# A change to a kernel

A Trainium2 kernel in raw Bass. Each change is traced through the code before it is run; then its result is given, and at the end why.

## The inputs

From the reference program:

~~~python
D_MODEL = 1024
BATCH = 1
SEQ = 256
DEPTH = 2
DEC_BATCH = 1
DEC_SEQ = 256
PAST_LEN = 128
GRID_W = 64
D_FF = 2816
N_EVEN = (DEPTH + 1) // 2
N_ODD = DEPTH // 2
EPS = 1e-6
POOL_WIDTH = D_MODEL // 2
POOL_GROUPS = 4
POOL_GROUP_W = POOL_WIDTH // POOL_GROUPS
POOL_WINDOWS = (2, 4, 8, 16)
HYENA_WIDTH = D_MODEL // 2
HYENA_BANDS = 16
HYENA_EMB = 1 + 2 * HYENA_BANDS
HYENA_FILTER_HIDDEN = 64
HYENA_SHORT = 3
HYENA_MOD_SHIFT = 0.05
HYENA_DECAY_TARGET = 1e-2
HYENA_FAST_DECAY_PCT = 0.3
HYENA_SLOW_DECAY_PCT = 1.5
AB_IN = POOL_WIDTH + 3 * HYENA_WIDTH
AB_OUT = POOL_WIDTH + HYENA_WIDTH
N_HEADS = 16
HEAD_DIM = D_MODEL // N_HEADS
NA_MAX_ROWS = 8
NA_COLS = 16
kernel_name = "hybrid_pool_hyena_natten_encoder"
~~~

The reference program's inputs, by name, type and shape:

~~~text
x_prompt: float32 [1, 256, 1024]
x_sample: float32 [1, 256, 1024]
norm_g: float32 [2, 3, 1024]
ffn_w_gate: float32 [2, 2, 1024, 2816]
ffn_w_up: float32 [2, 2, 1024, 2816]
ffn_w_down: float32 [2, 2, 2816, 1024]
w_in_ab: float32 [1, 1024, 2048]
pool_w: float32 [1, 4, 128, 128]
pool_scale: float32 [1, 512]
short_w: float32 [1, 3, 1536]
short_b: float32 [1, 1536]
filt_w1: float32 [1, 33, 64]
filt_b1: float32 [1, 64]
filt_w2: float32 [1, 64, 64]
filt_b2: float32 [1, 64]
filt_w3: float32 [1, 64, 64]
filt_b3: float32 [1, 64]
filt_freq: float32 [1, 64]
filt_w_out: float32 [1, 64, 1024]
filt_deltas: float32 [1, 1024]
hyena_bias: float32 [1, 512]
w_out_ab: float32 [1, 1024, 1024]
w_qkv: float32 [1, 1024, 3072]
q_norm_g: float32 [1, 64]
k_norm_g: float32 [1, 64]
rpb: float32 [1, 16, 15, 31]
w_o: float32 [1, 1024, 1024]
~~~

## The kernel

This version passes the check below. Parts that the changes do not touch are left out, as marked.

~~~python
from contextlib import ExitStack
import numpy as np
import concourse.bass as bass
from concourse import mybir
F32 = mybir.dt.float32
F32R = mybir.dt.float32r
ACT = mybir.ActivationFunctionType
ALU = mybir.AluOpType
AX = mybir.AxisListType
P = 128
D = 1024
KD = D // P
FF = 2816
KF = FF // P
SEQ = 256
NSEQ = 2
TOK = NSEQ * SEQ
TT = TOK // P
EPS = 1e-6
HEADS = 16
HD = 64
PAIRS = HEADS // 2
GRID_W = 64
ROWS = SEQ // GRID_W
RPB_R, RPB_C = 15, 31
DR = 2 * ROWS - 1
NA_COLS = 16
WINDOWS = (2, 4, 8, 16)
HW = 512
KH = HW // P
EMB, HID = 33, 64
NFREQ = SEQ
PAD = 8
PROW = SEQ + 2 * PAD
MAGIC = 1.5 * 2.0 ** 23
TWO_PI = 2.0 * np.pi
PI_A = 6.28125
PI_B = float(np.float32(np.round((TWO_PI - PI_A) * 2.0 ** 21) / 2.0 ** 21))
PI_C = float(np.float32(TWO_PI - PI_A - PI_B))
SIN_MAX = 3.1415925
C_ID, C_HEAD, C_EPS, C_T, C_MASK, C_ALL = 0, 128, 130, 131, 133, 197
V_NORM, V_PSCALE, V_SW, V_SB, V_GQ, V_GK, V_B1, V_FREQ, V_ALL = 0, 48, 52, 88, 100, 101, 102, 105, 106
UNIT_CREDIT, EVAC_CREDIT, LOW_CREDIT = 2, 2, 3
SCORE_CREDIT, TURN_CREDIT, VALUE_CREDIT, OUT_CREDIT, COPY_CREDIT, STORE_CREDIT = 4, 2, 2, 1, 1, 16
class Phase:
    def __init__(self, name, iters, slots, ktiles, groups_at):
        self.name, self.iters, self.slots, self.kt, self.groups_at = name, iters, slots, ktiles, groups_at
        self.per = slots
        self.gper = len(groups_at)
    def unit(self, i, j):
        return self.unit0 + self.per * i + j
    def group(self, i, j):
        return self.group0 + self.gper * i + self.groups_at.index(j)
# ... lines 54 to 56 left out
    phases = [up(0), down(0), Phase("w_in", KH, 4, KD, [0, 1, 2, 3]), Phase("w_out", 2, 4, KD, [0, 1, 2, 3]),
              up(1), down(1), up(2), down(2), Phase("qkv", PAIRS, 3, KD, [0, 1, 2]),
              Phase("w_o", 2, 4, KD, [0, 1, 2, 3]), up(3), down(3)]
    unit, group, uses = 0, KD, [0] * 4
    for n, ph in enumerate(phases):
        ph.unit0, ph.group0, ph.uses0 = unit, group, list(uses)
# ... lines 63 to 66 left out
        ph.next = phases[n + 1] if n + 1 < len(phases) else None
    return phases
def build_trunk(nc, a, y_prompt, y_sample):
    phases = plan()
    by = {ph.name: ph for ph in phases}
    NEXT_NORM = {"down0": 1, "w_out": 2, "down1": 3, "down2": 4, "w_o": 5}
    NEXT_NORM["down1"] = 3
    NORM_OF = {"up0": 0, "w_in": 1, "up1": 2, "up2": 3, "qkv": 4, "up3": 5}
# ... lines 75 to 78 left out
    w_in = a["w_in_ab"].rearrange("o (k p) f -> (o p) k f", p=P)
    w_out = a["w_out_ab"].rearrange("o (k p) f -> (o p) k f", p=P)
    w_qkv = a["w_qkv"].rearrange("o (k p) f -> (o p) k f", p=P)
    w_o = a["w_o"].rearrange("o (k p) f -> (o p) k f", p=P)
    bias_dram = nc.dram_tensor("bias_by_column", [GRID_W, HEADS, DR * GRID_W], F32).ap()
    with ExitStack() as ctx:
        def sb(name, shape, dt=F32, where=ctx):
            return where.enter_context(nc.sbuf_tensor(name, shape, dt))
        def sem(name):
            return ctx.enter_context(nc.semaphore(name))
        x = sb("x", [P, KD, TOK])
        xh = sb("xh", [P, KD, TOK], F32R)
        xl = sb("xl", [P, KD, TOK], F32R)
        raw = [sb(f"raw{s}", [P, KF // 2, P]) for s in range(4)]
        wh = [sb(f"wh{s}", [P, KF // 2, P], F32R) for s in range(2)]
        wl = [sb(f"wl{s}", [P, KF // 2, P], F32R) for s in range(2)]
        rbc = sb("rbc", [P, TOK])
        sqacc = sb("sqacc", [P, TOK])
        sqtmp = sb("sqtmp", [P, 2, TOK])
# ... lines 98 to 100 left out
        cst = sb("cst", [P, C_ALL])
        vrow = sb("vrow", [V_ALL, P])
        vec = sb("vec", [P, V_ALL])
# ... lines 104 to 107 left out
        ident = cst[:, C_ID:C_ID + P]
        def region(rows):
            own = ExitStack()
            got = [sb(*r, where=own) for r in rows]
            own.close()
            return got
        hh, hl = region([("hh", [P, KF, TOK], F32R), ("hl", [P, KF, TOK], F32R)])
        (xrow,) = region([("xrow", [P, TT, D])])
        own = ExitStack()
        dft = sb("dft", [P, 2, 2, NFREQ], where=own)
        idft = sb("idft", [P, 4, SEQ], where=own)
        icnt = sb("icnt", [P, 4, SEQ], where=own)
        kf = sb("kf", [P, 2, 2, HW], where=own)
        x0 = sb("x0", [P, KH, TOK], where=own)
# ... lines 122 to 138 left out
            ("wh2", [P, KD, P], F32R), ("wl2", [P, KD, P], F32R), ("qt", [P, TOK]), ("kt", [P, TOK]), ("vt", [P, TOK]),
            ("sqq", [P, TOK]), ("sqk", [P, TOK]), ("vs", [P, TT, P]),
            ("qh", [P, TOK], F32R), ("ql", [P, TOK], F32R), ("kh", [P, TOK], F32R), ("kl", [P, TOK], F32R),
            ("braw", [P, 2, 6 * GRID_W]), ("bmask", [P, 2, 6 * GRID_W]), ("sc", [P, 4, 2, SEQ]), ("pt", [P, 2, 2, SEQ]),
            ("oh", [P, KD, TOK], F32R), ("ol", [P, KD, TOK], F32R), ("rsum", [P, 2, 2]), ("nmax", [P, 2, 2]),
            ("rqk", [P, 2, TT, 2]), ("kwide", [P, TT, P])])
        wh, wl = wh + [wh2], wl + [wl2]
        bank = [ctx.enter_context(nc.psum_tensor(f"bank{b}", [P, TOK], F32)) for b in range(8)]
        raw_in = [sem(f"raw_in{s}") for s in range(4)]
        const_in, vec_in, filt_in, out_in = sem("const_in"), sem("vec_in"), sem("filt_in"), sem("out_in")
        x_in = [sem(f"x_in{s}") for s in range(TT)]
        mix_in, toep_in, braw_in = sem("mix_in"), sem("toep_in"), sem("braw_in")
        high, low, unit_done, evac = sem("high"), sem("low"), sem("unit_done"), sem("evac")
        xh_done, xl_done, sq_done, acc_done = sem("xh_done"), sem("xl_done"), sem("sq_done"), sem("acc_done")
        mean_mm, std_done, rbc_done, mean_of_done = sem("mean_mm"), sem("std_done"), sem("rbc_done"), sem("mean_of_done")
        silu_done, h_done, hh_done, hl_done = sem("silu_done"), sem("h_done"), sem("hh_done"), sem("hl_done")
        vec_mm, vec_done, f_mm, f_step, f_sin = sem("vec_mm"), sem("vec_done"), sem("f_mm"), sem("f_step"), sem("f_sin")
        f_clamp, x_mm, pv_mm = sem("f_clamp"), sem("x_mm"), sem("pv_mm")
# ... lines 157 to 176 left out
        def settle(eng):
            eng.wait_ge(low, LOW_CREDIT)
        def unit_bank(ph, i, j):
            if ph.name == "qkv":
                return (0, 1, 2 if isinstance(i, int) and i == 0 else 0)[j]
            return j // 2 if ph.name.startswith("down") else j
        def unit_source(ph, i, j):
            if ph.name.startswith("up"):
                return (wu if j % 2 else wg)[ffn_of[ph.name], :, :, bass.ds((2 * i + j // 2) * P, P)]
            if ph.name.startswith("down"):
                return wd[ffn_of[ph.name], :, (j % 2) * (KF // 2):(j % 2 + 1) * (KF // 2),
                          bass.ds((2 * i + j // 2) * P, P)]
            if ph.name == "w_in":
                return w_in[:, :, bass.ds((3 - j) * HW + i * P, P)]
            if ph.name == "qkv":
                return w_qkv[:, :, bass.ds(j * D + i * P, P)]
            return (w_out if ph.name == "w_out" else w_o)[:, :, bass.ds((4 * i + j) * P, P)]
        @block.sync
        def _(sp):
            for n in range(4):
                half = slice(n // 2 * (D // 2), (n // 2 + 1) * (D // 2))
                sp.dma_start(xrow[:, n % 2 * 2:n % 2 * 2 + 2, half],
                             (a["x_sample"] if n % 2 else a["x_prompt"])[0].rearrange("(t p) c -> p t c", p=P)[:, :, half])\
                  .then_inc(x_in[n], 16)
            def load(ph, i):
                for j in range(ph.per):
                    sp.wait_ge(low, ph.unit(i, j) - 2 + LOW_CREDIT)
                    sp.dma_start(raw[j][:, 0:ph.kt, :], unit_source(ph, i, j)).then_inc(raw_in[j], 16)
            for ph in phases:
                if ph.name == "w_in":
                    for i in range(ph.iters):
                        load(ph, i)
                else:
                    with sp.Fori(0, ph.iters) as i:
                        load(ph, i)
        def early(ph, i, j):
            return ph.name == "w_o" and isinstance(i, int) and i == 0 and j == 2
        def split_place(ph, i, j):
            return (j if ph.name == "qkv" or early(ph, i, j) else j % 2), j
        def ahead(ph, i, j, last):
            if j + 2 < ph.per:
                return ph, i, j + 2
            if last:
                return (ph.next, 0, j + 2 - ph.per) if ph.next else (None, 0, 0)
            return ph, i + 1, j + 2 - ph.per
        def split_high(act, ph, i, j):
            if ph is None:
                return
            w, r = split_place(ph, i, j)
            act.wait_ge(raw_in[r], 16 * (ph.uses0[r] + 1 + i))
            back = 2 if early(ph, i, j) else 1
            act.wait_ge(unit_done, ph.unit(i, j) - back + UNIT_CREDIT)
            act.activation(wh[w][:, 0:ph.kt, :], raw[r][:, 0:ph.kt, :], ACT.Copy).then_inc(high, 1)
        def split_low(dve, ph, i, j):
            if ph is None:
                return
            w, r = split_place(ph, i, j)
            dve.wait_ge(high, ph.unit(i, j) + 1)
            dve.tensor_tensor(wl[w][:, 0:ph.kt, :], raw[r][:, 0:ph.kt, :], wh[w][:, 0:ph.kt, :].bitcast(F32),
                              ALU.subtract).then_inc(low, 1)
        def chunk_base(norm):
            return KD * norm
        def out_chunk(ph, i, j):
            return 2 * i + j // 2 if ph.name.startswith("down") else 4 * i + j
        def phase_loop(eng, ph, body, after_first=None, first=0):
            if after_first or ph.name in NORM_OF or ph.name == "w_o":
                body(0, False)
                if after_first:
                    after_first()
                first = 1
            if ph.iters - 1 > first:
                with eng.Fori(first, ph.iters - 1) as i:
                    body(i, False)
            body(ph.iters - 1, True)
        @block.scalar
        def _(act):
            col = lambda n: vec[:, bass.ds(n, 1)]
            act.dma_start(cst[:, :], a["c_small"]).then_inc(const_in, 16)
            act.dma_start(vrow[:, :], a["v_params"]).then_inc(vec_in, 16)
            act.dma_start(zT[:, :], a["c_z"]).then_inc(filt_in, 16)
            act.dma_start(fw1[:, :], a["filt_w1"][0]).then_inc(filt_in, 16)
            act.dma_start(fw2[:, :], a["filt_w2"][0]).then_inc(filt_in, 16)
            act.dma_start(fw3[:, :], a["filt_w3"][0]).then_inc(filt_in, 16)
            def residual(ph, i, j, norm):
                d = out_chunk(ph, i, j)
                act.wait_ge(evac, ph.group(i, j) + 1 + EVAC_CREDIT)
                settle(act)
                residual_parts(norm, d, j // 2 % 2 if ph.name.startswith("down") else j % 2)
            def residual_parts(norm, d, parity):
                act.activation(xh[:, bass.ds(d, 1), :], x[:, bass.ds(d, 1), :], ACT.Copy,
                               scale=col(V_NORM + norm * KD + d)).then_inc(xh_done, 1)
                act.activation(sqtmp[:, parity, :], x[:, bass.ds(d, 1), :], ACT.Square).then_inc(sq_done, 1)
            def norm_std(norm):
                act.wait_ge(mean_mm, norm + 1)
                act.activation(rbc[:, :], bank[7][:, :], ACT.Sqrt, bias=cst[:, C_EPS:C_EPS + 1]).then_inc(std_done, 1)
            def evacuate(ph, i, j):
                if ph.name.startswith("up"):
                    f = 2 * i + j // 2
                    g, u = ga[j // 2], ua[j // 2]
                    if j % 2 == 0:
                        act.wait_ge(evac, ph.group(i, j) + 1 + EVAC_CREDIT)
                        act.activation(g[:, :], g[:, :], ACT.Silu).then_inc(silu_done, 1)
                    else:
                        act.wait_ge(h_done, KF * ffn_of[ph.name] + f + 1)
                        settle(act)
                        act.activation(hh[:, bass.ds(f, 1), :], u[:, :], ACT.Copy).then_inc(hh_done, 1)
                elif ph.name in NEXT_NORM:
                    if j in ph.groups_at:
                        residual(ph, i, j, NEXT_NORM[ph.name])
                elif ph.name == "down3":
                    if j in ph.groups_at:
                        s, d = j // 2, out_chunk(ph, i, j)
                        act.wait_ge(y_mm, d + 1)
                        act.wait_ge(y_out[s], 32 * i + STORE_CREDIT)
                        act.activation(ua[s][:, :], bank[2 + s][:, :], ACT.Copy).then_inc(y_copied, 1)
                        act.wait_ge(y_copied, d + 1 + COPY_CREDIT)
                        for n, y in enumerate((y_prompt, y_sample)):
                            act.dma_start(y[0].rearrange("(t p) c -> p t c", p=P)[:, :, bass.ds(d * P, P)],
                                          ua[s][:, n * SEQ:(n + 1) * SEQ].rearrange("p (t c) -> p t c", t=2))\
                               .then_inc(y_out[s], 16)
                elif ph.name == "w_in":
                    if j < 3:
                        at = (2 - j) * KH + i
                        dst = x0[:, bass.ds(i, 1), :] if j == 2 else ua[j][:, :]
                        act.wait_ge(evac, ph.group(i, j) + 1 + EVAC_CREDIT)
                        settle(act)
                        act.activation(dst, ga[j % 2][:, :], ACT.Identity, bias=col(V_SB + at),
                                       scale=col(V_SW + 3 * KH + at)).then_inc(conv_done, 1)
                    else:
                        act.wait_ge(ut_mm, i + 1)
                        settle(act)
                        act.activation(ut[:, :, bass.ds(i * P, P)], bank[7][:, :].rearrange("p (t c) -> p t c", t=TT),
                                       ACT.Copy).then_inc(ut_done, 1)
            for d in range(KD):
                act.wait_ge(evac, d + 1 + EVAC_CREDIT)
                if d >= 2:
                    act.wait_ge(acc_done, d - 1)
                residual_parts(0, d, d % 2)
                if d == 1:
                    split_high(act, phases[0], 0, 0)
                if d == 4:
                    split_high(act, phases[0], 0, 1)
            for r in range(DR):
                src = bass.AP(a["rpb"].tensor, (RPB_R // 2 - ROWS + 1 + r) * RPB_C + RPB_C // 2,
                              [[RPB_R * RPB_C, HEADS], [-1, GRID_W], [1, GRID_W]])
                act.dma_start(bias_dram[:, :, r * GRID_W:(r + 1) * GRID_W].rearrange("q h c -> h q c"), src)\
                   .then_inc(toep_in, 16)
            def attention(p, projects, attends, last):
                ph = by["qkv"]
                if projects:
# ... lines 327 to 335 left out
                    if not attends:
                        norm_std(NORM_OF["qkv"])
                    act.wait_ge(evac, ph.group(p, 0) + 1 + EVAC_CREDIT)
                    act.activation(sqq[:, :], qt[:, :], ACT.Square).then_inc(sqq_done, 1)
                def exps(h):
                    n = 4 * (p - 1) + h
# ... lines 342 to 393 left out
                def body(i, last):
                    for j in range(ph.per):
                        if last and ph.next:
                            evacuate(ph, i, j)
                        if not early(ph, i, j + 2):
                            split_high(act, *ahead(ph, i, j, last))
                        if ph.name in NORM_OF and isinstance(i, int) and i == 0 and j < 2:
                            if j == 0:
                                norm_std(NORM_OF[ph.name])
                            else:
                                evacuate(ph, i, 0)
                                evacuate(ph, i, 1)
                        elif not last or not ph.next:
                            evacuate(ph, i, j)
                return body
            for ph in phases:
# ... lines 410 to 442 left out
                if ph.name == "w_in":
                    for n in range(4):
                        act.wait_ge(kf_mm, n + 1)
                        act.activation(kf[:, n // 2, n % 2, :], bank[4 + n][:, :], ACT.Copy).then_inc(kf_done, 1)
                    for g in range(4):
                        act.wait_ge(mix_mm, g + 1)
                        act.activation(ah[:, g, :], bank[g][:, :], ACT.Copy,
                                       scale=col(V_PSCALE + g)).then_inc(ah_done, 1)
                    for c in range(KH):
                        act.wait_ge(gated, c + 1)
                        act.activation(ah[:, 4 + c, :], x0[:, c, :], ACT.Copy).then_inc(ah_done, 1)
            for s in range(2):
                act.wait_ge(y_out[s], 16 * KD + STORE_CREDIT)
        @block.vector
        def _(dve):
            col = lambda n, rows=P: vec[0:rows, bass.ds(n, 1)]
            dve.memset(sqacc[:, :], 0.0).then_inc(low, LOW_CREDIT)
            dve.memset(mean_of[:, :], 1.0 / D).then_inc(mean_of_done, 1)
            for n, (s, credit) in enumerate(((unit_done, UNIT_CREDIT), (evac, EVAC_CREDIT), (s_used, SCORE_CREDIT),
                                             (t_done, TURN_CREDIT), (pv_mm, VALUE_CREDIT), (ol_done, OUT_CREDIT),
                                             (y_copied, COPY_CREDIT), (y_out[0], STORE_CREDIT), (y_out[1], STORE_CREDIT))):
                dve.memset(sqtmp[:, 0, n:n + 1], 0.0).then_inc(s, credit)
            dve.wait_ge(low, LOW_CREDIT)
            dve.wait_ge(vec_mm, 1)
            dve.tensor_copy(vec[:, :], bank[7][:, 0:V_ALL]).then_inc(vec_done, 1)
            dve.wait_ge(vec_done, 1)
            dve.scalar_tensor_tensor(out=gqk[:, :], in0=vec[:, V_GQ:V_GQ + 1], scalar=HD ** -0.5,
                                     in1=vec[:, V_GK:V_GK + 1], op0=ALU.mult, op1=ALU.mult).then_inc(gqk_done, 1)
            def filter_layer(n):
                s = 6 * n
                dve.wait_ge(f_mm, n + 1)
                dve.tensor_scalar(fa[:, :], bank[6][0:HID, 0:SEQ], col(V_B1 + n, HID), col(V_FREQ, HID),
                                  ALU.add, ALU.mult).then_inc(f_step, 1)
                dve.wait_ge(f_step, s + 1)
                dve.tensor_scalar(fk[:, :], fa[:, :], 1.0 / TWO_PI, MAGIC, ALU.mult, ALU.add).then_inc(f_step, 1)
                dve.wait_ge(f_step, s + 2)
                dve.tensor_scalar(fk[:, :], fk[:, :], MAGIC, None, ALU.subtract).then_inc(f_step, 1)
                for m, part in enumerate((PI_A, PI_B, PI_C)):
                    dve.wait_ge(f_step, s + 3 + m)
                    ins = dve.scalar_tensor_tensor(out=fa[:, :], in0=fk[:, :], scalar=-part, in1=fa[:, :],
                                                   op0=ALU.mult, op1=ALU.add)
                    if m < 2:
                        ins.then_inc(f_step, 1)
                    else:
                        ins.then_inc(f_clamp, 1)
                dve.wait_ge(f_clamp, n + 1)
                dve.tensor_scalar(fa[:, :], fa[:, :], SIN_MAX, -SIN_MAX, ALU.min, ALU.max).then_inc(f_step, 1)
            def part_low(norm, d):
                dve.wait_ge(xh_done, chunk_base(norm) + d + 1)
                dve.scalar_tensor_tensor(out=xl[:, bass.ds(d, 1), :], in0=x[:, bass.ds(d, 1), :],
                                         scalar=col(V_NORM + norm * KD + d), in1=xh[:, bass.ds(d, 1), :].bitcast(F32),
                                         op0=ALU.mult, op1=ALU.subtract).then_inc(xl_done, 1)
            def residual_low(norm, d, parity):
                part_low(norm, d)
                dve.wait_ge(sq_done, chunk_base(norm) + d + 1)
                dve.wait_ge(acc_done, chunk_base(norm) + d)
                dve.tensor_tensor(sqacc[:, :], sqacc[:, :], sqtmp[:, parity, :], ALU.add).then_inc(acc_done, 1)
            def norm_factor(norm):
                dve.wait_ge(std_done, norm + 1)
                dve.reciprocal(rbc[:, :], rbc[:, :]).then_inc(rbc_done, 1)
                dve.wait_ge(rbc_done, 2 * norm + 1)
            def sums_cleared(norm):
                dve.memset(sqacc[:, :], 0.0).then_inc(rbc_done, 1)
                dve.wait_ge(rbc_done, 2 * norm + 2)
# ... lines 507 to 512 left out
            def evacuate(ph, i, j):
                if ph.name.startswith("up"):
                    n, f = KF * ffn_of[ph.name], 2 * i + j // 2
                    g, u = ga[j // 2], ua[j // 2]
                    scaled(ph, i, j, (u if j % 2 else g)[:, :], j)
                    if j % 2:
                        dve.wait_ge(silu_done, n + f + 1)
                        dve.wait_ge(evac, ph.group(i, j) + 1 + EVAC_CREDIT)
                        dve.tensor_tensor(u[:, :], g[:, :], u[:, :], ALU.mult).then_inc(h_done, 1)
                        dve.wait_ge(hh_done, n + f + 1)
                        dve.tensor_tensor(hl[:, bass.ds(f, 1), :], u[:, :], hh[:, bass.ds(f, 1), :].bitcast(F32),
                                          ALU.subtract).then_inc(hl_done, 1)
                elif ph.name == "w_in":
                    if j == 3:
                        scaled(ph, i, j, ppad[:, bass.ds(i, 1), :, PAD:PAD + SEQ].rearrange("p o s t -> p (o s) t"), 3,
                               "p (s t) -> p s t")
                        return
                    n = 3 * i + j
                    src = ga[j % 2]
                    if not isinstance(n, int) or n > 0:
                        dve.wait_ge(tap_done, 2 * n)
                    scaled(ph, i, j, src[:, :], j)
                    dst = x0[:, bass.ds(i, 1), :] if j == 2 else ua[j][:, :]
                    dst = dst.rearrange("p o (s t) -> p (o s) t", s=NSEQ) if j == 2 else dst.rearrange("p (s t) -> p s t", s=NSEQ)
                    src = src[:, :].rearrange("p (s t) -> p s t", s=NSEQ)
                    at = (2 - j) * KH + i
                    dve.wait_ge(conv_done, n + 1)
                    dve.scalar_tensor_tensor(out=dst[:, :, 1:SEQ], in0=src[:, :, 0:SEQ - 1], scalar=col(V_SW + at),
                                             in1=dst[:, :, 1:SEQ], op0=ALU.mult, op1=ALU.add).then_inc(tap_done, 1)
                    dve.wait_ge(tap_done, 2 * n + 1)
                    dve.scalar_tensor_tensor(out=dst[:, :, 0:SEQ - 1], in0=src[:, :, 1:SEQ],
                                             scalar=col(V_SW + 6 * KH + at), in1=dst[:, :, 0:SEQ - 1],
                                             op0=ALU.mult, op1=ALU.add).then_inc(tap_done, 1)
                    if j == 1:
                        dve.wait_ge(tap_done, 2 * n + 2)
                        dve.tensor_tensor(up[:, :], ua[0][:, :], ua[1][:, :], ALU.mult).then_inc(u_done, 1)
                elif j in ph.groups_at:
                    d = out_chunk(ph, i, j)
                    parity = j // 2 % 2 if ph.name.startswith("down") else j % 2
                    factor = 0.5 if ph.name.startswith("down") else 1.0
                    b = unit_bank(ph, i, j)
                    dve.wait_ge(unit_done, ph.unit(i, j) + 1 + UNIT_CREDIT)
                    out = ga[parity][:, :] if ph.name == "down3" else x[:, bass.ds(d, 1), :]
                    dve.scalar_tensor_tensor(out=out, in0=bank[b][:, :], scalar=factor, in1=x[:, bass.ds(d, 1), :],
                                             op0=ALU.mult, op1=ALU.add).then_inc(evac, 1)
                    if ph.name != "down3":
                        residual_low(NEXT_NORM[ph.name], d, parity)
            for d in range(KD):
                dve.wait_ge(x_mm, d + 1)
                dve.tensor_copy(x[:, d, :], bank[d][:, :]).then_inc(evac, 1)
            split_low(dve, phases[0], 0, 0)
            for d in range(KD):
                part_low(0, d)
                if d == 4:
                    split_low(dve, phases[0], 0, 1)
            def attention(p, projects, attends, last):
                ph = by["qkv"]
                def maxima(h):
                    s, a_ = h // 2, h % 2
                    n = 4 * (p - 1) + h
                    dve.wait_ge(s_mm, n + 1)
                    for t in range(2):
                        dve.scalar_tensor_tensor(out=sc[:, h, t, :], in0=bank[4 + h % 2][:, t * SEQ:(t + 1) * SEQ],
                                                 scalar=rqk[:, 0, 2 * s + t, a_:a_ + 1],
                                                 in1=bmask[:, a_, (2 - 2 * t) * GRID_W:(6 - 2 * t) * GRID_W],
                                                 op0=ALU.mult, op1=ALU.add).then_inc(s_used, 1)
                    dve.wait_ge(s_used, 2 * (n + 1) + SCORE_CREDIT)
                    dve.tensor_reduce(nmax[:, h % 2, :], sc[:, h, :, :], AX.X, ALU.max, negate=True)\
                       .then_inc(mx_done, 1)
                def normalise(h):
# ... lines 583 to 586 left out
                    for t in range(2):
                        dve.tensor_scalar(sc[:, h, t, :], sc[:, h, t, :], rsum[:, h % 2, t:t + 1], None,
                                          ALU.mult).then_inc(p_done, 1)
                if projects:
                    if attends:
# ... lines 592 to 629 left out
                if attends:
                    dve.wait_ge(oh_done, p)
                    dve.tensor_tensor(ol[:, bass.ds(p - 1, 1), :], bank[7][:, :],
                                      oh[:, bass.ds(p - 1, 1), :].bitcast(F32), ALU.subtract).then_inc(ol_done, 1)
            def main_body(ph):
                def body(i, last):
                    for j in range(ph.per):
                        if last and ph.next:
                            evacuate(ph, i, j)
                        if not early(ph, i, j + 2):
                            split_low(dve, *ahead(ph, i, j, last))
                        if ph.name in NORM_OF and isinstance(i, int) and i == 0 and j < 2:
                            if j == 0:
                                norm_factor(NORM_OF[ph.name])
                            else:
                                evacuate(ph, i, 0)
                                evacuate(ph, i, 1)
                                sums_cleared(NORM_OF[ph.name])
                        elif not last or not ph.next:
                            evacuate(ph, i, j)
                return body
            for ph in phases:
                if ph.name == "w_in":
                    dve.wait_ge(pad_done, 1)
                if ph.name == "down0":
                    for j in range(4):
                        split_low(dve, *ahead(ph, 0, j, False))
                        evacuate(ph, 0, j)
# ... lines 658 to 713 left out
        def _(pe):
            def three(out, w, k, b, hi, lo, at, start, stop, between=None):
                pe.matmul(out, wh[w][:, k, :], hi[:, at, :], start=start, stop=False)
                if between:
                    pe.wait_ge(*between)
                pe.matmul(out, wh[w][:, k, :], lo[:, at, :], start=False, stop=False)
                return pe.matmul(out, wl[w][:, k, :], hi[:, at, :], start=False, stop=stop)
            def bank_read(ph, i, j):
                at_start = isinstance(i, int) and i == 0 and j < 2
                if ph.name == "w_o" and at_start and j == 0:
                    return evac, ph.group0 + EVAC_CREDIT
                if ph.name == "qkv":
                    look = 1 if j or at_start else 2 if isinstance(i, int) and i == 1 else 0
                    if j == 2 and isinstance(i, int) and i == 0:
                        look = 3
                else:
                    look = 1 if at_start or len(ph.groups_at) == 2 else 3
                return evac, ph.group(i, ph.groups_at[j // 2] if ph.name.startswith("down") else j) - look + EVAC_CREDIT
            def unit(ph, i, j, waits=None, hooks={}, ks=None):
                w = split_place(ph, i, j)[0]
                half = ph.name.startswith("down")
                first = not half or j % 2 == 0
                ends = j in ph.groups_at
                hi, lo = ((hh, hl) if half else (ah, al) if ph.name == "w_out" else (oh, ol) if ph.name == "w_o"
                          else (xh, xl))
                b = unit_bank(ph, i, j)
                ks = ks or range(ph.kt)
                if ks[0] == 0:
                    pe.wait_ge(low, ph.unit(i, j) + 1 + LOW_CREDIT)
                if ks[0] == 0 and first and (ph.name == "qkv" or isinstance(i, int) and i == 0 and j == 0):
                    pe.wait_ge(*bank_read(ph, i, j))
                after = None
                if ph.name != "qkv" and ends:
                    after = bank_read(ph, i + (j + 1) // ph.per, (j + 1) % ph.per)
                for k in ks:
                    if k in hooks:
                        hooks[k]()
                    if waits and waits[k]:
                        pe.wait_ge(*waits[k])
                    last = three(bank[b][:, :], w, k, b, hi, lo, k + (KF // 2 if half and j % 2 else 0),
                                 start=first and k == 0, stop=ends and k == ph.kt - 1,
                                 between=after if k == ph.kt - 1 else None)
                if ks[-1] == ph.kt - 1:
                    last.then_inc(unit_done, 1)
            def norm_mean(norm):
                pe.wait_ge(mean_of_done, 1)
                pe.wait_ge(acc_done, chunk_base(norm) + KD)
                pe.matmul(bank[7][:, :], mean_of[:, :], sqacc[:, :], start=True, stop=True).then_inc(mean_mm, 1)
            pe.wait_ge(const_in, 16)
            pe.wait_ge(vec_in, 16)
            pe.transpose(bank[7][:, 0:V_ALL], vrow[:, :], cst[0:V_ALL, C_ID:C_ID + V_ALL]).then_inc(vec_mm, 1)
            for d in range(KD):
                if d % 4 == 0:
                    pe.wait_ge(x_in[d // 4 * 2], 16)
                    pe.wait_ge(x_in[d // 4 * 2 + 1], 16)
                if d == 7:
                    pe.wait_ge(vec_done, 1)
                for t in range(TT):
                    last = pe.transpose(bank[d][:, t * P:(t + 1) * P], xrow[:, t, d * P:(d + 1) * P], ident)
                last.then_inc(x_mm, 1)
            def filter_layer(n):
                if n == 0:
                    pe.wait_ge(filt_in, 64)
                else:
                    pe.wait_ge(f_sin, n)
                w, z = ((fw1, zT), (fw2, fh), (fw3, fh))[n]
                pe.matmul(bank[6][0:HID, 0:SEQ], w[:, :], z[:, :], start=True, stop=True).then_inc(f_mm, 1)
            def turn_u(i):
                pe.wait_ge(u_done, i + 1)
                if not isinstance(i, int) or i > 0:
                    pe.wait_ge(ut_done, i)
                    pe.wait_ge(filt_done, 4)
                for t in range(TT):
                    last = pe.transpose(bank[7][:, t * P:(t + 1) * P], up[:, t * P:(t + 1) * P], ident)
                last.then_inc(ut_mm, 1)
            def turn_y(d, s):
                pe.wait_ge(evac, by["down3"].group0 + d + 1 + EVAC_CREDIT)
                pe.wait_ge(y_copied, d - 1 + COPY_CREDIT)
                for t in range(TT):
# ... lines 793 to 848 left out
                def first_scores():
                    pe.wait_ge(kl_done, p)
                    pe.wait_ge(ql_done, p)
                    scores(0)
                def second_scores():
                    turn(0)
                    turn(1)
                    scores(1)
                def first_values():
                    pe.wait_ge(vs_done, p)
                    pe.wait_ge(ol_done, p - 1 + OUT_CREDIT)
                    values(p - 1, 0)
                    values(p - 1, 1)
                def second_values(pair):
                    values(pair, 2)
                    values(pair, 3)
                def leftovers():
                    turn_values()
                    if not isinstance(p, int) or p > 1:
                        second_values(p - 2)
# ... lines 869 to 892 left out
            for ph in phases:
# ... lines 894 to 900 left out
                def hooks_at(i, j, name=name):
                    if name == "down0" and isinstance(i, int) and j > 0:
                        return {2: lambda: filter_layer(j - 1)}
                    if name == "down3" and j == 2:
                        return {8: lambda: turn_y(2 * i, 0)}
                    if name == "down3" and j == 0 and not (isinstance(i, int) and i == 0):
                        return {8: lambda: turn_y(2 * i - 1, 1)}
                    return {}
                def first(ph=ph, name=name):
                    if name in NORM_OF:
                        norm = NORM_OF[name]
                        unit(ph, 0, 0, waits=[(xl_done, chunk_base(norm) + k + 1) for k in range(KD)])
                        unit(ph, 0, 1, hooks={1: lambda: norm_mean(norm)})
                        rest = range(2, ph.per)
                    elif name.startswith("down"):
                        done = KF * ffn_of[name]
                        unit(ph, 0, 0, waits=[(hl_done, done + KF - 2)] + [None] * (KF // 2 - 1))
                        unit(ph, 0, 1, waits=[None] * (KF // 2 - 2) + [(hl_done, done + KF - 1), (hl_done, done + KF)],
                             hooks=hooks_at(0, 1))
                        rest = range(2, ph.per)
                    else:
                        if name == "w_o":
                            attention(PAIRS, False, True, False)
                            rest = range(2, ph.per)
                        else:
                            unit(ph, 0, 0, waits=[(al_done, k + 1) for k in range(KD)])
                            rest = range(1, ph.per)
                    for j in rest:
                        unit(ph, 0, j, hooks=hooks_at(0, j))
                    if name == "w_in":
                        turn_u(0)
                        pe.wait_ge(mix_in, 16 * 7)
                        for n in range(4):
                            t, half = n // 2, n % 2
                            if n == 3:
                                pe.wait_ge(ut_done, 1)
                            pe.matmul(bank[4 + n][:, :], h3[:, t * P:(t + 1) * P], fwo[:, half * HW:(half + 1) * HW],
                                      start=True, stop=True).then_inc(filt_mm, 1)
                def body(i, last, ph=ph, name=name):
                    for j in range(ph.per):
                        unit(ph, i, j, hooks=hooks_at(i, j))
                    if name == "w_in":
                        turn_u(i)
                first()
                with pe.Fori(1, ph.iters) as i:
                    body(i, False)
                if name == "down3":
                    turn_y(KD - 1, 1)
                if name == "w_in":
                    pe.wait_ge(filt_done, 8)
# ... lines 951 to 985 left out
        def _(pool):
            pool.wait_ge(low, LOW_CREDIT)
            for d in range(KD):
                pool.wait_ge(sq_done, d + 1)
                if d:
                    pool.wait_ge(acc_done, d)
                pool.tensor_tensor(sqacc[:, :], sqacc[:, :], sqtmp[:, d % 2, :], ALU.add).then_inc(acc_done, 1)
            ph = by["w_in"]
            pool.wait_ge(unit_done, ph.unit0 + UNIT_CREDIT)
            pool.memset(ppad[:, :, :, :], 0.0).then_inc(pad_done, 1)
            pool.wait_ge(mix_in, 16 * 7)
            step = 0
            for g, w in enumerate(WINDOWS):
                if g:
                    pool.wait_ge(pooled, g)
                pool.wait_ge(evac, ph.group(g, 3) + 1 + EVAC_CREDIT)
                src, lo, hi = ppad[:, g, :, :], 0, PROW
                for n in range(g + 1):
                    back, ahead_ = (1, 0) if n == 0 else (2 ** (n - 1), 2 ** (n - 1))
                    lo, hi = lo + back, hi - ahead_
                    dst = win[n % 2]
                    pool.tensor_tensor(dst[:, :, lo:hi], src[:, :, lo - back:hi - back], src[:, :, lo + ahead_:hi + ahead_],
                                       ALU.add).then_inc(win_step, 1)
                    step += 1
                    pool.wait_ge(win_step, step)
                    src = dst
                mid = src[:, :, PAD:PAD + SEQ]
                inside = ppad[:, g, :, PAD:PAD + SEQ]
                pool.tensor_tensor(mid, mid, icnt[:, g:g + 1, :].to_broadcast([P, NSEQ, SEQ]), ALU.mult)\
                    .then_inc(win_step, 1)
                step += 1
                pool.wait_ge(win_step, step)
                pool.tensor_tensor(inside, mid, inside, ALU.subtract).then_inc(pooled, 1)
            for n in range(4):
                s, m = n // 2, n % 2
                part = [ga[0], ua[0]] if n % 2 == 0 else [ga[1], ua[1]]
                pool.wait_ge(prod_done, 4 * (n + 1))
                pool.tensor_tensor(spec[:, s, 0, m, :], spec[:, s, 0, m, :], part[0][:, :], ALU.subtract)\
                    .then_inc(spec_done, 1)
                pool.tensor_tensor(spec[:, s, 1, m, :], spec[:, s, 1, m, :], part[1][:, :], ALU.add)\
                    .then_inc(spec_done, 1)
            def mask(p, attends):
                pool.wait_ge(braw_in, 32 * (p + 1))
                if attends:
                    pool.wait_ge(mx_done, 4 * p)
                pool.tensor_tensor(bmask[:, :, :].rearrange("p h (r c) -> p (h r) c", c=GRID_W),
                                   braw[:, :, :].rearrange("p h (r c) -> p (h r) c", c=GRID_W),
                                   cst[:, C_MASK:C_MASK + GRID_W].unsqueeze(1).to_broadcast([P, 12, GRID_W]), ALU.add)\
                    .then_inc(mask_done, 1)
            def low_parts(p):
                pool.wait_ge(qh_done, p + 1)
                pool.tensor_tensor(ql[:, :], qt[:, :], qh[:, :].bitcast(F32), ALU.subtract).then_inc(ql_done, 1)
                pool.wait_ge(kh_done, p + 1)
                pool.tensor_tensor(kl[:, :], kt[:, :], kh[:, :].bitcast(F32), ALU.subtract).then_inc(kl_done, 1)
            mask(0, False)
            low_parts(0)
            with pool.Fori(1, PAIRS) as p:
                mask(p, True)
                low_parts(p)
# ... lines 1045 to 1069 left out
_INS = ["x_prompt", "x_sample", "norm_g", "ffn_w_gate", "ffn_w_up", "ffn_w_down", "w_in_ab", "pool_w", "pool_scale",
        "short_w", "short_b", "filt_w1", "filt_b1", "filt_w2", "filt_b2", "filt_w3", "filt_b3", "filt_freq",
        "filt_w_out", "filt_deltas", "hyena_bias", "w_out_ab", "w_qkv", "q_norm_g", "k_norm_g", "rpb", "w_o"]
def parameter_rows(g):
    rows = [g["norm_g"].reshape(-1, P), g["pool_scale"].reshape(-1, P), g["short_w"].reshape(-1, P),
            g["short_b"].reshape(-1, P)]
    rows += [np.tile(g[name], (1, 2)) for name in ("q_norm_g", "k_norm_g", "filt_b1", "filt_b2", "filt_b3", "filt_freq")]
    return np.concatenate(rows)
def kernel(**inputs):
# ... lines 1079 to 1084 left out
    args = {name: nc.dram_tensor(f"in_{name}", v.shape, mybir.dt.from_np(v.dtype), kind="ExternalInput").ap()
            for name, v in given.items()}
    outs = [nc.dram_tensor(name, (1, SEQ, D), F32, kind="ExternalOutput").ap() for name in ("y_prompt", "y_sample")]
# ... lines 1088 to 1091 left out
~~~

## The check

Each version is built for the chip and then run in the instruction-level simulator with its race detector on. The run must end, and the outputs must be finite and agree with the reference within bounds. A version can fail by a data race, a semaphore race, a deadlock, NaN or inf, wrong values, a read of memory that it has not written, or a refusal by the build. The simulator fills memory that was never written with NaN and refuses most reads of bytes that still belong to an earlier tile.

## Change 1, to the kernel above

~~~diff
--- before.py
+++ after.py
@@ -112,7 +112,8 @@
             own.close()
             return got
         hh, hl = region([("hh", [P, KF, TOK], F32R), ("hl", [P, KF, TOK], F32R)])
-        (xrow,) = region([("xrow", [P, TT, D])])
+        xrow, wh_c, wl_c, wh_d, wl_d = region([("xrow", [P, TT, D]), ("wh_c", [P, KD, P], F32R), ("wl_c", [P, KD, P], F32R),
+                                               ("wh_d", [P, KD, P], F32R), ("wl_d", [P, KD, P], F32R)])
         own = ExitStack()
         dft = sb("dft", [P, 2, 2, NFREQ], where=own)
         idft = sb("idft", [P, 4, SEQ], where=own)
@@ -142,9 +143,10 @@
             ("braw", [P, 2, 6 * GRID_W]), ("bmask", [P, 2, 6 * GRID_W]), ("sc", [P, 4, 2, SEQ]), ("pt", [P, 2, 2, SEQ]),
             ("oh", [P, KD, TOK], F32R), ("ol", [P, KD, TOK], F32R), ("rsum", [P, 2, 2]), ("nmax", [P, 2, 2]),
             ("rqk", [P, 2, TT, 2]), ("kwide", [P, TT, P])])
-        wh, wl = wh + [wh2], wl + [wl2]
+        wh, wl = wh + [wh2, wh_c, wh_d], wl + [wl2, wl_c, wl_d]
         bank = [ctx.enter_context(nc.psum_tensor(f"bank{b}", [P, TOK], F32)) for b in range(8)]
         raw_in = [sem(f"raw_in{s}") for s in range(4)]
+        ident_in = sem("ident_in")
         const_in, vec_in, filt_in, out_in = sem("const_in"), sem("vec_in"), sem("filt_in"), sem("out_in")
         x_in = [sem(f"x_in{s}") for s in range(TT)]
         mix_in, toep_in, braw_in = sem("mix_in"), sem("toep_in"), sem("braw_in")
@@ -193,17 +195,21 @@
             return (w_out if ph.name == "w_out" else w_o)[:, :, bass.ds((4 * i + j) * P, P)]
         @block.sync
         def _(sp):
-            for n in range(4):
-                half = slice(n // 2 * (D // 2), (n // 2 + 1) * (D // 2))
-                sp.dma_start(xrow[:, n % 2 * 2:n % 2 * 2 + 2, half],
-                             (a["x_sample"] if n % 2 else a["x_prompt"])[0].rearrange("(t p) c -> p t c", p=P)[:, :, half])\
-                  .then_inc(x_in[n], 16)
             def load(ph, i):
                 for j in range(ph.per):
                     sp.wait_ge(low, ph.unit(i, j) - 2 + LOW_CREDIT)
                     sp.dma_start(raw[j][:, 0:ph.kt, :], unit_source(ph, i, j)).then_inc(raw_in[j], 16)
+            for n in range(4):
+                cols = slice(n * 2 * P, (n + 1) * 2 * P)
+                for s, src in enumerate((a["x_prompt"], a["x_sample"])):
+                    sp.dma_start(xrow[:, 2 * s:2 * s + 2, cols], src[0].rearrange("(t p) c -> p t c", p=P)[:, :, cols])\
+                      .then_inc(x_in[n], 16)
+                sp.dma_start(raw[n][:, 0:KD, :], unit_source(phases[0], 0, n)).then_inc(raw_in[n], 16)
             for ph in phases:
-                if ph.name == "w_in":
+                if ph.name == "up0":
+                    with sp.Fori(1, ph.iters) as i:
+                        load(ph, i)
+                elif ph.name == "w_in":
                     for i in range(ph.iters):
                         load(ph, i)
                 else:
@@ -211,7 +217,11 @@
                         load(ph, i)
         def early(ph, i, j):
             return ph.name == "w_o" and isinstance(i, int) and i == 0 and j == 2
+        def opens(ph, i):
+            return ph.name == "up0" and isinstance(i, int) and i == 0
         def split_place(ph, i, j):
+            if opens(ph, i) and j > 1:
+                return j + 1, j
             return (j if ph.name == "qkv" or early(ph, i, j) else j % 2), j
         def ahead(ph, i, j, last):
             if j + 2 < ph.per:
@@ -224,8 +234,9 @@
                 return
             w, r = split_place(ph, i, j)
             act.wait_ge(raw_in[r], 16 * (ph.uses0[r] + 1 + i))
-            back = 2 if early(ph, i, j) else 1
-            act.wait_ge(unit_done, ph.unit(i, j) - back + UNIT_CREDIT)
+            if not opens(ph, i):
+                back = 3 if ph.name == "up0" and isinstance(i, int) and i == 1 else 2 if early(ph, i, j) else 1
+                act.wait_ge(unit_done, ph.unit(i, j) - back + UNIT_CREDIT)
             act.activation(wh[w][:, 0:ph.kt, :], raw[r][:, 0:ph.kt, :], ACT.Copy).then_inc(high, 1)
         def split_low(dve, ph, i, j):
             if ph is None:
@@ -239,7 +250,9 @@
         def out_chunk(ph, i, j):
             return 2 * i + j // 2 if ph.name.startswith("down") else 4 * i + j
         def phase_loop(eng, ph, body, after_first=None, first=0):
-            if after_first or ph.name in NORM_OF or ph.name == "w_o":
+            if ph.name == "up0":
+                first = 1
+            elif after_first or ph.name in NORM_OF or ph.name == "w_o":
                 body(0, False)
                 if after_first:
                     after_first()
@@ -251,8 +264,9 @@
         @block.scalar
         def _(act):
             col = lambda n: vec[:, bass.ds(n, 1)]
-            act.dma_start(cst[:, :], a["c_small"]).then_inc(const_in, 16)
+            act.dma_start(ident, a["c_small"][:, C_ID:C_ID + P]).then_inc(ident_in, 16)
             act.dma_start(vrow[:, :], a["v_params"]).then_inc(vec_in, 16)
+            act.dma_start(cst[:, P:C_ALL], a["c_small"][:, P:C_ALL]).then_inc(const_in, 16)
             act.dma_start(zT[:, :], a["c_z"]).then_inc(filt_in, 16)
             act.dma_start(fw1[:, :], a["filt_w1"][0]).then_inc(filt_in, 16)
             act.dma_start(fw2[:, :], a["filt_w2"][0]).then_inc(filt_in, 16)
@@ -307,15 +321,25 @@
                         settle(act)
                         act.activation(ut[:, :, bass.ds(i * P, P)], bank[7][:, :].rearrange("p (t c) -> p t c", t=TT),
                                        ACT.Copy).then_inc(ut_done, 1)
+            act.wait_ge(vec_done, 1)
             for d in range(KD):
-                act.wait_ge(evac, d + 1 + EVAC_CREDIT)
-                if d >= 2:
-                    act.wait_ge(acc_done, d - 1)
-                residual_parts(0, d, d % 2)
-                if d == 1:
-                    split_high(act, phases[0], 0, 0)
-                if d == 4:
-                    split_high(act, phases[0], 0, 1)
+                act.wait_ge(x_mm, d + 1)
+                act.activation(xh[:, d, :], bank[4 + d % 4][:, :], ACT.Copy, scale=col(V_NORM + d)).then_inc(xh_done, 1)
+                if d % 2:
+                    split_high(act, phases[0], 0, d // 2)
+                    for e in (d - 1, d):
+                        act.wait_ge(evac, e + 1 + EVAC_CREDIT)
+                        if e >= 2:
+                            act.wait_ge(acc_done, e - 1)
+                        act.activation(sqtmp[:, e % 2, :], x[:, e, :], ACT.Square).then_inc(sq_done, 1)
+            split_high(act, phases[0], 1, 0)
+            act.wait_ge(const_in, 16)
+            norm_std(0)
+            evacuate(phases[0], 0, 0)
+            split_high(act, phases[0], 1, 1)
+            evacuate(phases[0], 0, 1)
+            evacuate(phases[0], 0, 2)
+            evacuate(phases[0], 0, 3)
             for r in range(DR):
                 src = bass.AP(a["rpb"].tensor, (RPB_R // 2 - ROWS + 1 + r) * RPB_C + RPB_C // 2,
                               [[RPB_R * RPB_C, HEADS], [-1, GRID_W], [1, GRID_W]])
@@ -464,7 +488,7 @@
                 dve.memset(sqtmp[:, 0, n:n + 1], 0.0).then_inc(s, credit)
             dve.wait_ge(low, LOW_CREDIT)
             dve.wait_ge(vec_mm, 1)
-            dve.tensor_copy(vec[:, :], bank[7][:, 0:V_ALL]).then_inc(vec_done, 1)
+            dve.tensor_copy(vec[:, :], bank[0][:, 0:V_ALL]).then_inc(vec_done, 1)
             dve.wait_ge(vec_done, 1)
             dve.scalar_tensor_tensor(out=gqk[:, :], in0=vec[:, V_GQ:V_GQ + 1], scalar=HD ** -0.5,
                                      in1=vec[:, V_GK:V_GK + 1], op0=ALU.mult, op1=ALU.mult).then_inc(gqk_done, 1)
@@ -557,14 +581,15 @@
                                              op0=ALU.mult, op1=ALU.add).then_inc(evac, 1)
                     if ph.name != "down3":
                         residual_low(NEXT_NORM[ph.name], d, parity)
-            for d in range(KD):
-                dve.wait_ge(x_mm, d + 1)
-                dve.tensor_copy(x[:, d, :], bank[d][:, :]).then_inc(evac, 1)
-            split_low(dve, phases[0], 0, 0)
-            for d in range(KD):
-                part_low(0, d)
-                if d == 4:
-                    split_low(dve, phases[0], 0, 1)
+            for d in range(0, KD, 2):
+                for e in (d, d + 1):
+                    dve.wait_ge(xh_done, e + 1)
+                    dve.scalar_tensor_tensor(out=xl[:, e, :], in0=bank[4 + e % 4][:, :], scalar=col(V_NORM + e),
+                                             in1=xh[:, e, :].bitcast(F32), op0=ALU.mult, op1=ALU.subtract)\
+                       .then_inc(xl_done, 1)
+                for e in (d, d + 1):
+                    dve.tensor_copy(x[:, e, :], bank[4 + e % 4][:, :]).then_inc(evac, 1)
+                split_low(dve, phases[0], 0, d // 2)
             def attention(p, projects, attends, last):
                 ph = by["qkv"]
                 def maxima(h):
@@ -648,6 +673,14 @@
                         elif not last or not ph.next:
                             evacuate(ph, i, j)
                 return body
+            norm_factor(0)
+            evacuate(phases[0], 0, 0)
+            split_low(dve, phases[0], 1, 0)
+            evacuate(phases[0], 0, 1)
+            sums_cleared(0)
+            split_low(dve, phases[0], 1, 1)
+            evacuate(phases[0], 0, 2)
+            evacuate(phases[0], 0, 3)
             for ph in phases:
                 if ph.name == "w_in":
                     dve.wait_ge(pad_done, 1)
@@ -759,18 +792,47 @@
                 pe.wait_ge(mean_of_done, 1)
                 pe.wait_ge(acc_done, chunk_base(norm) + KD)
                 pe.matmul(bank[7][:, :], mean_of[:, :], sqacc[:, :], start=True, stop=True).then_inc(mean_mm, 1)
-            pe.wait_ge(const_in, 16)
-            pe.wait_ge(vec_in, 16)
-            pe.transpose(bank[7][:, 0:V_ALL], vrow[:, :], cst[0:V_ALL, C_ID:C_ID + V_ALL]).then_inc(vec_mm, 1)
-            for d in range(KD):
-                if d % 4 == 0:
-                    pe.wait_ge(x_in[d // 4 * 2], 16)
-                    pe.wait_ge(x_in[d // 4 * 2 + 1], 16)
-                if d == 7:
-                    pe.wait_ge(vec_done, 1)
-                for t in range(TT):
-                    last = pe.transpose(bank[d][:, t * P:(t + 1) * P], xrow[:, t, d * P:(d + 1) * P], ident)
-                last.then_inc(x_mm, 1)
+            def opening():
+                ph = phases[0]
+                pe.wait_ge(ident_in, 16)
+                pe.wait_ge(vec_in, 16)
+                pe.transpose(bank[0][:, 0:V_ALL], vrow[:, :], cst[0:V_ALL, C_ID:C_ID + V_ALL]).then_inc(vec_mm, 1)
+                def turn_x(n):
+                    pe.wait_ge(x_in[n], 32)
+                    for d in (2 * n, 2 * n + 1):
+                        if d >= 4:
+                            pe.wait_ge(evac, d - 3 + EVAC_CREDIT)
+                        for t in range(TT):
+                            last = pe.transpose(bank[4 + d % 4][:, t * P:(t + 1) * P], xrow[:, t, d * P:(d + 1) * P], ident)
+                        last.then_inc(x_mm, 1)
+                def tiles(j, ks):
+                    w = split_place(ph, 0, j)[0]
+                    for k in ks:
+                        if k == 0:
+                            pe.wait_ge(low, ph.unit(0, j) + 1 + LOW_CREDIT)
+                        pe.wait_ge(xl_done, k + 1)
+                        after = bank_read(ph, 1, 0) if j == 3 and k == KD - 1 else None
+                        last = three(bank[j][:, :], w, k, j, xh, xl, k, start=k == 0, stop=k == KD - 1, between=after)
+                        if k == KD - 1:
+                            last.then_inc(unit_done, 1)
+                turn_x(0)
+                pe.wait_ge(vec_done, 1)
+                tiles(0, range(0, 2))
+                turn_x(1)
+                tiles(0, range(2, 4))
+                tiles(1, range(0, 4))
+                turn_x(2)
+                for j in range(2):
+                    tiles(j, range(4, 6))
+                turn_x(3)
+                tiles(2, range(0, 6))
+                for j in range(3):
+                    tiles(j, range(6, 8))
+                tiles(3, range(0, 4))
+                pe.wait_ge(const_in, 16)
+                norm_mean(0)
+                tiles(3, range(4, 8))
+            opening()
             def filter_layer(n):
                 if n == 0:
                     pe.wait_ge(filt_in, 64)
@@ -941,7 +1003,8 @@
                         unit(ph, i, j, hooks=hooks_at(i, j))
                     if name == "w_in":
                         turn_u(i)
-                first()
+                if name != "up0":
+                    first()
                 with pe.Fori(1, ph.iters) as i:
                     body(i, False)
                 if name == "down3":
~~~

### Trace

1. The diff, in order.
- Region: `wh_c`, `wl_c`, `wh_d` and `wl_d` join `xrow`, over `hh`/`hl`. They become entries 3 and 4 of `wh` and `wl`.
- New semaphore `ident_in`.
- SP: eight x loads, two per `x_in[n]`, with the four up0 trip-0 weight loads between them. up0's loop starts at 1.
- `opens`/`split_place`: up0 trip 0 with j 2, 3 uses entries 3, 4. `split_high` skips its `unit_done` wait there and uses back 3 at i = 1.
- `phase_loop`: up0 starts at 1.
- ACT: the constants load is split; `xh` is made from banks 4–7; up0 trip 0 is written out.
- DVE: `vec` comes from bank 0, `xl` from PSUM; up0 trip 0 is written out.
- PE: `opening()` interleaves transposes and units 0–3; `first()` is skipped for up0.

2. Memory. `hh` is 22·512·4 = 45056 bytes and `hl` the same. `xrow` is 4·1024·4 = 16384, and the four new tensors are 4096 each, ending at 32768. The region stays smaller than `hh`+`hl`, so no space is added.
Aliasing: `hh[f]` covers bytes 2048f onward. f = 0..7 lies on `xrow`, 8–9 on `wh_c`, 10–11 on `wl_c`, 12–13 on `wh_d`, 14–15 on `wl_d`.
Can `hh[0]` overwrite `xrow` while it is being transposed? ACT has passed `act.wait_ge(x_mm, d + 1)` with d = 7, so every transpose is complete.
Can `hh[8]` hit unit 2's weights? It is written in trip 4, after ACT waits for `h_done` of a later unit, which DVE raises after that unit. Matmuls complete in program order, so units 2 and 3 are over.

3. Loads. `x_in[n]` gets 16 from each of two DMAs, and PE waits for 32, the full sum, so neither can stand in for the other.
Columns `n*2*P:(n+1)*2*P` hold chunks 2n and 2n+1, matching `turn_x(n)`.
`raw[n]` is loaded once with no wait and is new memory. Trip 1 reloads `raw[0]` after `low` ≥ 4−2+3, that is two real `split_low`s. Unit 0's split has then been read by ACT (through `high`) and DVE. For j = 3 it is `low` ≥ 5+3, which needs unit 4's split.

4. Constants. `ident` is columns 0–127. The `vrow` transpose needs `cst[0:106, 0:106]`, all inside it, and PE waits for `ident_in` and `vec_in`. EPS is column 130, in the second DMA. ACT executes `act.wait_ge(const_in, 16)` before `norm_std(0)`, and PE waits for it before `norm_mean(0)`. Pool's mask columns are read after Pool waits for later `evac` values, which follow PE's work and hence that wait.

5. PSUM. `vec` is in bank 0. Does `tiles(0, ...)` overwrite it too early? `pe.wait_ge(vec_done, 1)` stands between.
Chunks 0–3 go to fresh banks 4–7. Chunk 4 returns to bank 4 after `evac` ≥ 1+2. `evac` 1 is the DVE copy of chunk 0; DVE is strict FIFO and read the bank for `xl[0]` earlier, after `xh_done` ≥ 1, so ACT's read is over too. Chunk 7 waits for `evac` ≥ 4+2, the copy of chunk 3.
Bank collision between ACT and DVE: ACT reads bank 4+d%4 before `xh_done` d+1, and DVE reads it only after. ACT at chunk 4 needs `x_mm` 5, hence chunk 0 evacuated; ACT at chunk 5 likewise needs chunk 1. No bank is shared at one time.
`norm_mean(0)` writes bank 7: it waits for `acc_done` ≥ 8, which needs `sq_done` 8, which needs `evac` 8. Chunk 7 is read out.

6. First reads. `xh[:, d, :]` uses `vec` on ACT after `act.wait_ge(vec_done, 1)`. `xl` takes one PSUM tensor and one SBUF tensor plus a pointer scalar, legal for VectorE. The value x·g − xh equals the old `part_low`. PE reads chunk k after `xl_done` ≥ k+1, which implies `xh_done`. Squares of chunk e wait for `evac` e+1 and, from e = 2, `acc_done` ≥ e−1; chunk 2 reuses `sqtmp[0]` after chunk 0 was added.

7. Units. For j = 2, `split_high`, `split_low` and `tiles` all take entry 3; for j = 3, entry 4. Each bank gets k = 0..7 once:
- unit 0 in 0–1, 2–3, 4–5, 6–7;
- unit 1 in 0–3, 4–5, 6–7;
- unit 2 in 0–5, 6–7;
- unit 3 in 0–3, 4–7.

start is at k = 0 and stop at 7. Open groups lie in different banks, so by the Trainium skill's PSUM page their zero regions do not meet. `unit_done` rises in the order 0, 1, 2, 3.

8. Is there a cycle? PE `tiles(0, 0..1)` needs `low` 1 and `xl` 2. ACT: xh0, xh1, split 0. DVE: xl0, xl1, copies 0 and 1, split 0. Of the x transposes, only `turn_x(0)` is required.
Middle: `turn_x(2)` needs `evac` 1 and 2 (real), given. `tiles(0/1, 4..5)` need `xl` 6, which needs ACT chunks 4 and 5 after squares 2 and 3. Those need `evac` 4 and `acc_done` 2, and Pool supplies the latter from squares 0 and 1.
`tiles(2)` needs real `low` 3: DVE's d = 4 pass, ACT's split 2 after xh5. That is available after `turn_x(2)`. `tiles(3)` needs split 3, after xh7.

9. The end of the opening. The last tile has `between` = `bank_read(ph, 1, 0)`: group 8+4, look 3, so real `evac` ≥ 9, the evacuation of unit 0. Can that depend on PE's later work? DVE needs `std_done` 1, ACT needs `mean_mm` 1, and `norm_mean(0)` is issued before `tiles(3, 4..7)`. ACT first does `split_high(1, 0)`: `raw_in[0]` ≥ 32 and real `unit_done` ≥ 4−3 = 1, both available. There is no cycle, and bank 0 is free for unit 4.

10. Reuse of weight slots. Unit 4 takes `wh[0]`, last read by unit 0: count 1 suffices. Unit 5 takes `wh[1]`: 5−3 = 2, units 0 and 1. Unit 6 is split inside `phase_loop` with a register i (back 1): count 5, so unit 4 is done. The main body at trip 1 splits (1,2), (1,3), (2,0), (2,1); (1,0) and (1,1) were split in the opening. Nothing is skipped or doubled.

11. ACT and DVE handshake. DVE: evacuate 0, split_low 4 (needs `high` 5, given before `norm_std`), evacuate 1, needing `silu_done` 1 and then `hh_done` 1. ACT: silu, `split_high(1,1)` needing `raw_in[1]` ≥ 32 and `unit_done` 2, then waits for `h_done` 1. SP's load of `raw[1]` needs real `low` 3, already reached. DVE clears `sqacc` after `std_done`, so PE has read it. `rbc_done` reaches 2 as before. Chunks 2 and 3 follow in the old order.

12. Left out: `scaled`, `plan` in part, and the phase drivers that call `phase_loop`. Their arguments here are those already used for trip 0, and up0 has no visible special driver; the verdict does not rest on them.

13. Weighing. The riskiest new access is the reuse of banks 4–7 for chunks 4–7 with two reading engines; `pe.wait_ge(evac, d - 3 + EVAC_CREDIT)` with DVE's `xh_done` wait closes it. The next riskiest is the wait inside unit 3, closed by the mean matmul issued ahead of it. No fault was found, so the forecast is a pass, with some doubt from unseen lines.

Verdict before the run: it passes the check (chance of passing: 86 in 100).

### Result

The version passed the check. It also gave the right result on a Trainium2 chip.

## Why change 1 passed

A near version read memory that it had not written, or went out of bounds:

~~~text
RuntimeError: Attempt to read data for psum tensor bank7 (id: 8) accessed memory that's uninitialized
~~~

From that version to this one:

~~~diff
--- before.py
+++ after.py
@@ -489,5 +489,5 @@
             dve.wait_ge(low, LOW_CREDIT)
             dve.wait_ge(vec_mm, 1)
-            dve.tensor_copy(vec[:, :], bank[7][:, 0:V_ALL]).then_inc(vec_done, 1)
+            dve.tensor_copy(vec[:, :], bank[0][:, 0:V_ALL]).then_inc(vec_done, 1)
             dve.wait_ge(vec_done, 1)
             dve.scalar_tensor_tensor(out=gqk[:, :], in0=vec[:, V_GQ:V_GQ + 1], scalar=HD ** -0.5,
~~~

The easiest place to break was the hand-over of the parameter vectors. `opening()` now transposes `vrow` with `pe.transpose(bank[0][:, 0:V_ALL], ...)` and raises `vec_mm`. VectorE must therefore read the same bank, and `dve.tensor_copy(vec[:, :], bank[0][:, 0:V_ALL])` does.

The near version kept `bank[7]` in that copy, while its transpose, like this version's, wrote bank 0. `dve.wait_ge(vec_mm, 1)` was met, but it announced another bank. Nothing could have filled bank 7 by then: its first writer is chunk 3 in `turn_x(1)`, which PE issues only after `pe.wait_ge(vec_done, 1)`, and `vec_done` comes from that very copy. The read is therefore of unwritten PSUM on every schedule, as the message about `bank7` says. In the kernel before the change, transpose and copy both named bank 7.

Bank 0 is then reused safely, because the same `vec_done` wait precedes `tiles(0, range(0, 2))`.

The deciding rule comes from the code and the message: a semaphore orders a read but does not fill the bank it names. The other tight reuse, chunks 4 to 7 in banks 4 to 7, is held by `pe.wait_ge(evac, d - 3 + EVAC_CREDIT)`.

The trace in hindsight. The forecast was right. Step 5 decided it: it places `vec` in bank 0 and orders the reuse of that bank by `vec_done`, though it never quotes the transpose beside the copy, which is the pair the near version broke. The recount agrees: the region is 32768 bytes; chunk 7 waits for real `evac` 4; the last tile of unit 3 waits for real `evac` 9; units 4 and 5 need `unit_done` 1 and 2. Step 12 rested on left-out lines and assumed that up0 has no special driver; the pass settles that doubt for this build.

To carry over. When a change moves a PSUM result to another bank, pair the writer's bank with the bank named by every reader behind its semaphore, since the wait is met whichever bank the reader names. Then check that the bank's next writer waits for that read.
